# Attention block epilogue: normalisation kept at the block's last head, transposes and gating moved into the next block's head loop

A Trainium2 kernel in Tile, reviewed for correctness before it was run.

## The reference

~~~python
import jax, jax.numpy as jnp
from jax import lax
import numpy as np
D_MODEL = 1024
BATCH = 1
SEQ = 2048
DEPTH = 2
ATT_HEADS = 8
HEAD_DIM = 64
ATT_WIDTH = ATT_HEADS * HEAD_DIM
IDX_HEADS = 8
IDX_DIM = 64
TOPK_MAX = 256
Q_BLOCK = 128
CONV_WIDTH = D_MODEL // 2
CONV_KERNEL = 31
SHORT_WIDTH = D_MODEL
SHORT_KERNEL = 3
ROPE_THETA = 10000.0
EPS = 1e-6
EVEN_SPLIT = (ATT_WIDTH, HEAD_DIM, HEAD_DIM, IDX_HEADS * IDX_DIM, IDX_DIM, IDX_HEADS,
              ATT_WIDTH, 2 * CONV_WIDTH, CONV_WIDTH)
EVEN_IN = sum(EVEN_SPLIT)
EVEN_MIX = ATT_WIDTH + CONV_WIDTH
ODD_IN = 4 * SHORT_WIDTH
N_EVEN = (DEPTH + 1) // 2
N_ODD = DEPTH // 2
kernel_name = "hybrid_dsa_conformer_shortconv_trunk"
def _split(u, sizes):
    idx = np.cumsum(np.array(sizes))[:-1].tolist()
    return jnp.split(u, idx, axis=-1)
def rms_norm(x, g):
    xf = x.astype(jnp.float32)
    y = xf * lax.rsqrt(jnp.mean(xf * xf, axis=-1, keepdims=True) + EPS)
    return (y * g.astype(jnp.float32)).astype(x.dtype)
def layer_norm(x, g, b):
    xf = x.astype(jnp.float32)
    mu = jnp.mean(xf, axis=-1, keepdims=True)
    xc = xf - mu
    var = jnp.mean(xc * xc, axis=-1, keepdims=True)
    y = xc * lax.rsqrt(var + EPS) * g.astype(jnp.float32) + b.astype(jnp.float32)
    return y.astype(x.dtype)
def rope(x, pos):
    d = x.shape[-1]
    half = d // 2
    inv = ROPE_THETA ** (-jnp.arange(half, dtype=jnp.float32) / half)
    ang = pos.astype(jnp.float32)[..., None] * inv
    ang = ang.reshape(ang.shape[:2] + (1,) * (x.ndim - 3) + (half,))
    cos, sin = jnp.cos(ang), jnp.sin(ang)
    xf = x.astype(jnp.float32)
    x1, x2 = xf[..., :half], xf[..., half:]
    out = jnp.concatenate([x1 * cos - x2 * sin, x2 * cos + x1 * sin], axis=-1)
    return out.astype(x.dtype)
def causal_depthwise_conv(x, w):
    K, C = w.shape
    return lax.conv_general_dilated(
        x, w[:, None, :].astype(x.dtype), window_strides=(1,), padding=((K - 1, 0),),
        dimension_numbers=('NWC', 'WIO', 'NWC'), feature_group_count=C)
def dsa_attention(q, k, v, q_idx, k_idx, w_idx):
    Bn, S, H, dh = q.shape
    L = S
    topk = min(TOPK_MAX, L // 4)
    nb = S // Q_BLOCK
    kf, vf, kif = k.astype(jnp.float32), v.astype(jnp.float32), k_idx.astype(jnp.float32)
    key_pos = jnp.arange(L)
    def to_blocks(a):
        return a.reshape((Bn, nb, Q_BLOCK) + a.shape[2:]).swapaxes(0, 1)
    def block(args):
        qb, qib, wb, t = args
        dots = jnp.einsum('bqhd,bsd->bqhs', qib.astype(jnp.float32), kif)
        score = jnp.einsum('bqh,bqhs->bqs', wb.astype(jnp.float32), jax.nn.relu(dots))
        causal = key_pos[None, :] <= t[:, None]
        score = jnp.where(causal[None], score, -jnp.inf)
        _, sel = lax.top_k(score, topk)
        kg = jax.vmap(lambda kb, ib: kb[ib])(kf, sel)
        vg = jax.vmap(lambda vb, ib: vb[ib])(vf, sel)
        logits = jnp.einsum('bqhd,bqkd->bqhk', qb.astype(jnp.float32), kg) * (dh ** -0.5)
        valid = sel <= t[None, :, None]
        logits = jnp.where(valid[:, :, None, :], logits, -jnp.inf)
        p = jax.nn.softmax(logits, axis=-1)
        return jnp.einsum('bqhk,bqkd->bqhd', p, vg).astype(q.dtype)
    t_blocks = jnp.arange(S).reshape(nb, Q_BLOCK)
    out = lax.map(block, (to_blocks(q), to_blocks(q_idx), to_blocks(w_idx), t_blocks))
    return out.swapaxes(0, 1).reshape(Bn, S, H, dh)
def setup_inputs(seed: int = 0) -> dict:
    key = jax.random.key(seed)
    ks = jax.random.split(key, 16)
    def nrm(k, shape, s):
        return jax.random.normal(k, shape, jnp.float32) * s
    x = jax.random.normal(ks[0], (BATCH, SEQ, D_MODEL), jnp.float32)
    positions = jnp.tile(jnp.arange(SEQ, dtype=jnp.int32)[None, :], (BATCH, 1))
    norm_g = 1.0 + nrm(ks[1], (DEPTH, D_MODEL), 0.02)
    w_in_even = nrm(ks[2], (N_EVEN, D_MODEL, EVEN_IN), D_MODEL ** -0.5)
    w_out_even = nrm(ks[3], (N_EVEN, EVEN_MIX, D_MODEL), EVEN_MIX ** -0.5)
    conv_b_w = nrm(ks[4], (N_EVEN, CONV_KERNEL, CONV_WIDTH), CONV_KERNEL ** -0.5)
    conv_b_bias = nrm(ks[5], (N_EVEN, CONV_WIDTH), 0.02)
    conv_ln_g = 1.0 + nrm(ks[6], (N_EVEN, CONV_WIDTH), 0.02)
    conv_ln_b = nrm(ks[7], (N_EVEN, CONV_WIDTH), 0.02)
    w_in_odd = nrm(ks[8], (N_ODD, D_MODEL, ODD_IN), D_MODEL ** -0.5)
    conv_c_w = nrm(ks[9], (N_ODD, SHORT_KERNEL, SHORT_WIDTH), SHORT_KERNEL ** -0.5)
    w_out_odd = nrm(ks[10], (N_ODD, SHORT_WIDTH, D_MODEL), SHORT_WIDTH ** -0.5)
    final_g = 1.0 + nrm(ks[11], (D_MODEL,), 0.02)
    return {"x": x, "positions": positions, "norm_g": norm_g,
            "w_in_even": w_in_even, "w_out_even": w_out_even,
            "conv_b_w": conv_b_w, "conv_b_bias": conv_b_bias,
            "conv_ln_g": conv_ln_g, "conv_ln_b": conv_ln_b,
            "w_in_odd": w_in_odd, "conv_c_w": conv_c_w, "w_out_odd": w_out_odd,
            "final_g": final_g}
def even_layer(h, pos, w_in, w_out, cb_w, cb_bias, ln_g, ln_b):
    Bn, S, _ = h.shape
    u = h @ w_in
    q, k, v, qi, ki, wi, gate_a, glu_b, gate_b = _split(u, EVEN_SPLIT)
    q = rope(q.reshape(Bn, S, ATT_HEADS, HEAD_DIM), pos)
    k = rope(k, pos)
    qi = rope(qi.reshape(Bn, S, IDX_HEADS, IDX_DIM), pos)
    ki = rope(ki, pos)
    wi = wi * (IDX_HEADS ** -0.5 * IDX_DIM ** -0.5)
    a = dsa_attention(q, k, v, qi, ki, wi).reshape(Bn, S, ATT_WIDTH)
    a = a * jax.nn.silu(gate_a)
    g_lin, g_gate = jnp.split(glu_b, 2, axis=-1)
    c = g_lin * jax.nn.sigmoid(g_gate)
    c = causal_depthwise_conv(c, cb_w) + cb_bias
    c = jax.nn.silu(layer_norm(c, ln_g, ln_b))
    c = c * jax.nn.silu(gate_b)
    return jnp.concatenate([a, c], axis=-1) @ w_out
def odd_layer(h, w_in, conv_w, w_out):
    u = h @ w_in
    b_gate, c_gate, xin, gate = jnp.split(u, 4, axis=-1)
    y = b_gate * causal_depthwise_conv(c_gate * xin, conv_w)
    return (y * jax.nn.silu(gate)) @ w_out
def reference(x, positions, norm_g, w_in_even, w_out_even, conv_b_w, conv_b_bias,
              conv_ln_g, conv_ln_b, w_in_odd, conv_c_w, w_out_odd, final_g):
    for l in range(DEPTH):
        h = rms_norm(x, norm_g[l])
        i = l // 2
        if l % 2 == 0:
            x = x + even_layer(h, positions, w_in_even[i], w_out_even[i], conv_b_w[i],
                               conv_b_bias[i], conv_ln_g[i], conv_ln_b[i])
        else:
            x = x + odd_layer(h, w_in_odd[i], conv_c_w[i], w_out_odd[i])
    return rms_norm(x, final_g)
_drawn_inputs = setup_inputs
def setup_inputs(seed=0):
    import zlib
    import numpy as np
    out = dict(_drawn_inputs(seed))
    spreads = {}
    factors = {'conv_b_bias': 4.48, 'conv_ln_g': 7.015, 'conv_ln_b': 8.0, 'final_g': 2.827}
    for name, (base, spread) in spreads.items():
        noise = np.random.default_rng([zlib.crc32(name.encode()), seed]).standard_normal(out[name].shape)
        drawn = base * np.exp(spread * noise) if base else spread * noise
        out[name] = __import__('jax').numpy.asarray(drawn.astype(out[name].dtype))
    for name, factor in factors.items():
        out[name] = (out[name] * factor).astype(out[name].dtype)
    return out
~~~

## The kernel before

This version passed the check below.

Parts that the change does not touch are left out, as marked.

~~~python
import math
from contextlib import ExitStack
from statistics import NormalDist
import numpy as np
import concourse.bass as bass
import concourse.tile as tile
from concourse import mybir
from concourse.masks import make_identity
from concourse._compat import with_exitstack
FP32 = mybir.dt.float32
F16 = mybir.dt.float16
BF16 = mybir.dt.bfloat16
I32 = mybir.dt.int32
AF = mybir.ActivationFunctionType
ALU = mybir.AluOpType
PSUM = bass.MemoryType.PSUM
DRAM = bass.MemoryType.DRAM
P = 128
S = 2048
D = 1024
KD = D // P
NB = S // P
CH = 512
NCH = S // CH
TT = CH // P
H = 8
HD = 64
CW = 512
NJ = CW // P
CK = 31
TOPK = 256
EPS = 1e-6
NEG = -1e30
FAR = -3e38
TINY = 2.0 ** -119
TARGET = 248.5
SLACK = 57.0
NCOUNT = 7
NCAND = 16
NWT = 2
LOOK = 2
ALONE = 1
ATR = 3.5
CE, CX, CN0, CNR, R0, R1, R2 = 1.5, 3.0, 1.0, 0.85, 1.65, 1.65, 2.3
ORDER = ('ggqgqg', 'ggqgqg', 'gggg', 'qq')
EX = 1
TQ, TP = 2, 4
NA, NB1, KE, LG = 9, 7, 2, 1
SX = 2.0 ** 5
SW = 2.0 ** 8
SQ = 2.0 ** 4
SM = 2.0 ** 4
SY = 2.0 ** 2
UN = 1.0 / (SX * SW)
WT = 256
T_K, T_QI, T_KI, T_Q, T_GLU, T_GA, T_GB, NTE = 0, 1, 2, 3, 5, 9, 11, 13
NTW = D // WT
OFF = {}
# ... lines 59 to 62 left out
NPAR = _n
TAB_INV, TAB_Z, TAB_G, TAB_IDX, NTAB = 0, 64, 64 + NB, 64 + 2 * NB, 64 + 2 * NB + 18
@with_exitstack
def trunk_kernel(ctx: ExitStack, tc: tile.TileContext, xT, pos, wE, woE, wO, woO, par, tab, outT):
    nc = tc.nc
    V, A, G, T, SP = nc.vector, nc.scalar, nc.gpsimd, nc.tensor, nc.sync
    PL0, STK = G, V
    PRI = None
    XG = (1, 3, 5, 7)
    XLV, STV, RPV = 1, 1, 0
    const = ctx.enter_context(tc.tile_pool(name="const", bufs=1))
    dram = ctx.enter_context(tc.tile_pool(name="dram", bufs=1, space=DRAM))
    par_sb = const.tile([P, NPAR], FP32, name="par_sb")
    tab_sb = const.tile([P, NTAB], FP32, name="tab_sb")
# ... lines 77 to 79 left out
    id32 = const.tile([P, P], FP32, name="id32")
    id16 = const.tile([P, P], F16, name="id16")
    ones = const.tile([P, P], FP32, name="ones")
    inv512 = const.tile([P, P], FP32, name="inv512")
    wi = const.tile([P, NB, H], FP32, name="wi")
    bad = const.tile([P, NB], FP32, name="bad")
    cwt = const.tile([P, NJ, CK], FP32, name="cwt")
    zpad = const.tile([P, CK - 1], FP32, name="zpad")
    k_dr = dram.tile([P, 2, S], F16, name="k_dr")
    v_dr = dram.tile([P, NB, 2, HD], F16, name="v_dr")
    q_dr = [dram.tile([P, H, P], F16, name=f"q_dr{b}") for b in range(NB)]
    ga_dr = [dram.tile([P, 4, P], FP32, name=f"ga_dr{b}") for b in range(NB)]
    sc_dr = {b: dram.tile([P, (b + 1) * P], FP32, name=f"sc_dr{b}") for b in range(TT, NB)}
    mb_dr = {b: dram.tile([P, (b + 1) * P], BF16, name=f"mb_dr{b}") for b in range(2, NB)}
    cg_dr = [dram.tile([P, CK - 1 + S], FP32, name=f"cg_dr{j}") for j in range(NJ)]
    ma_dr = dram.tile([P, 2, 4, CH], F16, name="ma_dr")
    gb_dr = [dram.tile([P, NJ, CH], FP32, name=f"gb_dr{c}") for c in range(NCH)]
    mc_dr = dram.tile([P, 2, NJ, CH], F16, name="mc_dr")
    xs_dr = [dram.tile([P, 2, KD, CH], F16, name=f"xs_dr{c}") for c in range(NCH)]
    wp = ctx.enter_context(tc.tile_pool(name="wp", bufs=NWT))
    stg = ctx.enter_context(tc.tile_pool(name="stg", bufs=2))
    xp = ctx.enter_context(tc.tile_pool(name="xp", bufs=2))
    w_dr = {}
    URGENT = {(wE.tensor.name, t) for t in (T_K, T_QI, T_KI)}
    state = {"mm": None, "gate": None, "first": None, "stage": None, "scanned": False}
    def paced(ins):
        if state["gate"] is not None:
            tc.add_manual_dep(ins.ins, state["gate"].ins.name, mybir.DependencyInfo(mybir.DependencyClass.NoSync, mybir.DependencyReason.DATA), reason="pace")
# ... lines 108 to 122 left out
    def newton_rsqrt(pool, a, shape, tag, steps=3):
        r = pool.tile(shape, FP32, name=f"{tag}_r")[:, 0:a.shape[1]]
        t = pool.tile(shape, FP32, name=f"{tag}_t")[:, 0:a.shape[1]]
# ... lines 126 to 135 left out
    def row_diag(pool, ps_pool, sq, inv_n, out_scale, n=TT):
        st = ps_pool.tile([P, CH], FP32, name="ps_m")
        for i in range(n):
            T.matmul(out=st[:, i:i + 1], lhsT=sq[:, i * P:(i + 1) * P], rhs=ones[:, 0:1], start=True, stop=True)
        a = pool.tile([P, TT], FP32, name="rs_a")[:, 0:n]
        V.tensor_scalar(out=a, in0=st[:, 0:n], scalar1=inv_n, scalar2=EPS, op0=ALU.mult, op1=ALU.add)
        r = newton_rsqrt(pool, a, [P, TT], "rs")[:, 0:n]
        dg = pool.tile([P, TT, P], FP32, name="rs_d", bufs=1)
        state["rstd"] = V.scalar_tensor_tensor(out=dg[:, 0:n, :], in0=id32.rearrange("p (o t) -> p o t", o=1).broadcast_to([P, n, P]), scalar=out_scale,
                                               in1=r.rearrange("p (i o) -> p i o", o=1).broadcast_to([P, n, P]), op0=ALU.mult, op1=ALU.mult)
        return dg
    def spread(ps_pool, dg, n=TT):
        rb = ps_pool.tile([P, CH], FP32, name="ps_m")
        paced(T.matmul(out=rb[:, 0:n * P], lhsT=ones, rhs=dg[:, 0:n, :].rearrange("p i t -> p (i t)"), start=True, stop=True))
        return rb
    def square_into(pool, acc, t, first, eng, tile=None):
# ... lines 152 to 154 left out
        s = tile() if tile else pool.tile([P, CH], FP32, name="sq", bufs=1)
        s = s[:, 0:t.shape[1]]
        A.activation(out=s, in_=t, func=AF.Square)
        paced(eng.tensor_tensor(out=acc, in0=acc, in1=s, op=ALU.add))
    def split(out_hi, out_lo, src, eng=V):
        A.copy(out=out_hi, in_=src)
# ... lines 161 to 168 left out
    def weight(pool, stage_pool, src, t):
        key = (src.tensor.name, t)
        wt = pool.tile([P, 2, KD, WT], F16, name="wt")
# ... lines 172 to 174 left out
        w_dr[key] = dram.tile([P, 2, KD, WT], F16, name=f"w_{key[0]}_{t}")
        for q in range(4):
            ks = slice(2 * q, 2 * q + 2)
            st = state["stage"]() if state["stage"] else stage_pool.tile([P, 2, WT], FP32, name="w_stage")
            SP.dma_start(out=st, in_=src[t, :, ks, :])
            if key in URGENT:
                A.activation(out=wt[:, 0, ks, :], in_=st, func=AF.Copy, scale=SW)
                paced(V.scalar_tensor_tensor(out=wt[:, 1, ks, :], in0=st, scalar=SW, in1=wt[:, 0, ks, :], op0=ALU.mult, op1=ALU.subtract))
            else:
                A.activation(out=st, in_=st, func=AF.Copy, scale=SW)
# ... lines 185 to 188 left out
    GATES = ((T_GB, 0), (T_GB, 1), (T_GA, 0), (T_GA, 1))
# ... lines 190 to 202 left out
    def conv_norm(c, pool, aux, ps_pool, sink, sums=None):
        cv = pool.tile([P, NJ, CH], FP32, name="cv")
        s = pool.tile([P, CH], FP32, name="cn_s")
        cb, lng, lnb = pr("cb"), pr("lg"), pr("lb")
        for j in range(NJ):
            ci = pool.tile([P, CK - 1 + CH], FP32, name="cin")
            SP.dma_start(out=ci, in_=cg_dr[j][:, c * CH:c * CH + CK - 1 + CH])
            out = cv[:, j, :]
            acc = sums() if sums else out
            paced(A.activation(out=acc, in_=ci[:, 0:CH], func=AF.Identity, scale=cwt[:, j, 0:1], bias=cb[:, j:j + 1]))
            for t in range(1, CK):
                ins = V.scalar_tensor_tensor(out=out if t == CK - 1 else acc, in0=ci[:, t:t + CH], scalar=cwt[:, j, t:t + 1], in1=acc, op0=ALU.mult, op1=ALU.add)
                if t % 8 == 1:
                    paced(ins)
                if t % 8 == 0:
                    yield
# ... lines 219 to 222 left out
        mu = ps_pool.tile([P, CH], FP32, name="ps_m")
        T.matmul(out=mu, lhsT=inv512, rhs=s, start=True, stop=True)
        ssq = pool.tile([P, CH], FP32, name="cn_q")
# ... lines 226 to 233 left out
        for j in range(NJ):
# ... lines 235 to 237 left out
            th = pool.tile([P, CH], FP32, name="cn_s")
            A.activation(out=th, in_=x, func=AF.Tanh, scale=0.5)
            V.scalar_tensor_tensor(out=x, in0=th, scalar=1.0, in1=x, op0=ALU.add, op1=ALU.mult)
            gb = pool.tile([P, CH], FP32, name="cn_q")
# ... lines 242 to 245 left out
    def general(scs, get):
# ... lines 247 to 271 left out
        for n, b in enumerate(bl):
            W = (b + 1) * P
# ... lines 274 to 281 left out
    LSC = HD ** -0.5 / (SQ * SQ)
    SEG, SSEG = 1024, 512
    def attention(blocks, tiles, scores, context, vv, eng, look, sink):
        group = tiles["av"]
        def begin(b):
            W = (b + 1) * P
            qs = tiles["qs"]()
            SP.dma_start(out=qs, in_=q_dr[b])
            mb = tiles["mb"]()[:, 0:W]
            if b < 2:
                G.memset(mb, 0.0)
                G.affine_select(out=mb[:, b * P:W], in_=mb[:, b * P:W], pattern=[[-1, P]], compare_op=ALU.is_ge, fill=NEG, base=0, channel_multiplier=1)
            else:
                SP.dma_start(out=mb, in_=mb_dr[b])
            return {"b": b, "qs": qs, "mb": mb, "ss": tiles["ss"]()}
        def weights_of(blk, h):
            b, mb = blk["b"], blk["mb"]
            W = (b + 1) * P
            m2 = tiles["m2"]()
            last, segs = None, []
            for si, s0 in enumerate(range(0, W, SSEG)):
                w = min(SSEG, W - s0)
                ps = scores(h, blk["qs"], s0, w)
                lg = tiles["lg"]()[:, 0:w]
                V.tensor_tensor_reduce(out=lg, in0=ps[:, 0:w], in1=mb[:, s0:s0 + w], scale=-LSC,
                                       scalar=-FAR if last is None else last, op0=ALU.add, op1=ALU.min, accum_out=m2[:, si:si + 1])
                last = m2[:, si:si + 1]
                segs.append((s0, w, lg))
            parts = []
            for si, (s0, w, e) in enumerate(segs):
                n = w // P
                A.activation(out=e, in_=e, func=AF.Exp, bias=last, scale=-1.0, accum_out=blk["ss"][:, h, si:si + 1])
                pp = tiles["pp"]()[:, 0:2 * w]
                A.copy(out=pp[:, 0:w], in_=e)
                eng.tensor_tensor(out=pp[:, w:2 * w], in0=e, in1=pp[:, 0:w], op=ALU.subtract)
                pt = tiles["pt"]()[:, 0:2 * n, :]
                SP.dma_start_transpose(out=pt, in_=pp)
                parts += [(s0 // P + t, pt[:, t, :], pt[:, n + t, :]) for t in range(n)]
            return parts
        def values_of(blk, h, parts):
            b, i = blk["b"], h % group
            if i == 0:
                state["av"] = context()
            if h == 0:
                blk["an"] = tiles["a"]()
                blk["ga"] = tiles["ga"]()
                SP.dma_start(out=blk["ga"], in_=ga_dr[b])
            av, an = state["av"], blk["an"]
            for kt, hi, lo in parts:
                if b < TT:
                    T.matmul(out=av, lhsT=hi, rhs=vv[:, kt, 0, :], start=kt == 0, stop=False)
                    T.matmul(out=av, lhsT=hi, rhs=vv[:, kt, 1, :], start=False, stop=False)
                    T.matmul(out=av, lhsT=lo, rhs=vv[:, kt, 0, :], start=False, stop=kt == b)
                    continue
                order = ((hi, 2 * HD), (lo, HD)) if kt == 0 else ((lo, HD), (hi, 2 * HD))
                for n, (p, w) in enumerate(order):
                    ins = T.matmul(out=av[:, i, 0:w], lhsT=p, rhs=vv[:, kt].rearrange("p a d -> p (a d)")[:, 0:w], start=kt + n == 0, stop=kt == b and n == 1)
                    if kt + n == 0:
                        paced(ins)
            if b < TT:
                A.copy(out=an[:, h, :], in_=av)
            elif i == group - 1:
                part = an[:, h - i:h + 1, :]
                A.copy(out=part, in_=av[:, :, 0:HD])
                V.tensor_tensor(out=part, in0=av[:, :, HD:2 * HD], in1=part, op=ALU.add)
        def end(blk):
            b, an, ss = blk["b"], blk["an"], blk["ss"]
            ns = -(-(b + 1) * P // SSEG)
            rc = tiles["rc"]()
            if ns > 1:
                V.tensor_reduce(out=rc, in_=ss[:, :, 0:ns], axis=mybir.AxisListType.X, op=ALU.add)
                V.reciprocal(out=rc, in_=rc)
            else:
                V.reciprocal(out=rc, in_=ss[:, :, 0])
            V.tensor_scalar(out=rc, in0=rc, scalar1=SM / SQ, scalar2=None, op0=ALU.mult)
            V.tensor_tensor(out=an, in0=an, in1=rc.rearrange("p (h o) -> p h o", o=1).broadcast_to([P, H, HD]), op=ALU.mult)
            tp = tiles["tp"]()
            af = an.rearrange("p h d -> p (h d)")
            for n in range(4):
                T.transpose(out=tp[:, n, :], in_=af[:, n * P:(n + 1) * P], identity=id32)
            at2 = tiles["a2"]()
            V.tensor_tensor(out=at2, in0=tp, in1=blk["ga"], op=ALU.mult)
            sink(b, at2)
        waiting = []
        def retire():
            blk, h, parts = waiting.pop(0)
            values_of(blk, h, parts)
            if h == H - 1:
                end(blk)
        for b in blocks:
            blk = begin(b)
            for h in range(H):
                waiting.append((blk, h, weights_of(blk, h)))
                if len(waiting) > look:
                    retire()
                yield
        while waiting:
            retire()
            yield
    with ExitStack() as es:
        csp = es.enter_context(tc.tile_pool(name="csp", bufs=1))
        e1 = es.enter_context(tc.tile_pool(name="e1", bufs=2))
        p0 = es.enter_context(tc.tile_pool(name="p0", bufs=2))
        cvp = es.enter_context(tc.tile_pool(name="cvp", bufs=1))
        at0 = es.enter_context(tc.tile_pool(name="at0", bufs=2))
        tk = es.enter_context(tc.tile_pool(name="tk", bufs=2))
        scp = es.enter_context(tc.tile_pool(name="scp", bufs=1))
        ps_p = es.enter_context(tc.tile_pool(name="ps_p", bufs=2, space=PSUM))
        ps_i = es.enter_context(tc.tile_pool(name="ps_i", bufs=2, space=PSUM))
        ps_t = es.enter_context(tc.tile_pool(name="ps_t", bufs=1, space=PSUM))
        ps_m = es.enter_context(tc.tile_pool(name="ps_m", bufs=1, space=PSUM))
        cos1 = csp.tile([P, NB, 32], FP32, name="cos1")
        sin1 = csp.tile([P, NB, 32], FP32, name="sin1")
        ki = csp.tile([P, 2, S], F16, name="ki")
        tiny = csp.tile([P, S], FP32, name="tiny")
        def load_x(c, k, t):
            SP.dma_start(out=t, in_=xT[k * P:(k + 1) * P, c * CH:(c + 1) * CH])
            return t
        def x_tile(c, k):
            t = p0.tile([P, CH], FP32, name="x_in", bufs=2)
            return load_x(c, k, t)
        def stats(c, held=None):
            eng = V if c <= STV else G
            acc = p0.tile([P, CH], FP32, name="ssum", bufs=1)
            for k in range(KD):
                x = held[k] if held else x_tile(c, k)
                square_into(p0, acc, x, k == 0, eng, (lambda: e1.tile([P, CH], FP32, name="th")) if c <= 1 else None)
            return acc
        def normalize(c, acc):
            g0 = pr("g0")
            rb = row_rstd(p0, ps_m, acc, 1.0 / D, SX)
            xh = xp.tile([P, KD, CH], F16, name="xh")
            xl = xp.tile([P, KD, CH], F16, name="xl")
            for k in range(KD):
                t = x_tile(c, k)
                V.scalar_tensor_tensor(out=t, in0=t, scalar=g0[:, k:k + 1], in1=rb, op0=ALU.mult, op1=ALU.mult)
                split(xh[:, k, :], xl[:, k, :], t, V if c <= XLV else G)
            SP.dma_start(out=xs_dr[c][:, 0], in_=xh)
            SP.dma_start(out=xs_dr[c][:, 1], in_=xl)
            return xh, xl
        def first_normalize(c, acc, held):
            g0 = pr("g0")
            rb = row_rstd(p0, ps_m, acc, 1.0 / D, SX)
            xh = xp.tile([P, KD, CH], F16, name="xh")
            xl = xp.tile([P, KD, CH], F16, name="xl")
            state["gate"] = state["rstd"]
            if c == 0:
                state["rstd0"] = state["rstd"]
            def then(ins):
                paced(ins)
                state["gate"] = ins
            def lo(k):
                if k in XG:
                    G.tensor_tensor(out=xl[:, k, :], in0=held[k], in1=xh[:, k, :], op=ALU.subtract)
                else:
                    then(V.tensor_tensor(out=xl[:, k, :], in0=held[k], in1=xh[:, k, :], op=ALU.subtract))
            for k in range(KD):
                then(V.scalar_tensor_tensor(out=held[k], in0=held[k], scalar=g0[:, k:k + 1], in1=rb, op0=ALU.mult, op1=ALU.mult))
                A.copy(out=xh[:, k, :], in_=held[k])
                if k > 0:
                    lo(k - 1)
            lo(KD - 1)
            state["normed"] = state["gate"]
            state["gate"] = None
            for z, t in enumerate((xh, xl)):
                SP.dma_start(out=xs_dr[c][:, z], in_=t)
            return xh, xl
        def reload(c):
            xh = xp.tile([P, KD, CH], F16, name="xh")
            xl = xp.tile([P, KD, CH], F16, name="xl")
            for k in range(0, KD, 4):
                SP.dma_start(out=xh[:, k:k + 4, :], in_=xs_dr[c][:, 0, k:k + 4])
                SP.dma_start(out=xl[:, k:k + 4, :], in_=xs_dr[c][:, 1, k:k + 4])
            return xh, xl
        def setup():
            make_identity(nc, id32)
            V.tensor_copy(out=id16, in_=id32)
            V.memset(ones, 1.0)
            V.memset(inv512, 1.0 / CW)
# ... lines 461 to 468 left out
        def angles(posi):
            posf = p0.tile([P, NB], FP32, name="posf", bufs=1)
            V.tensor_copy(out=posf, in_=posi)
            inv = tab_sb[:, TAB_INV:TAB_INV + 32]
            tp = 2.0 * math.pi
            parts = []
            rest = tp
            for bits in (5, 13, 21):
                v = math.floor(rest * 2.0 ** bits) / 2.0 ** bits
                parts.append(v)
                rest -= v
            parts.append(float(np.float32(rest)))
            av = [e1.tile([P, 1024], FP32, name="relu").rearrange("p (n b f) -> p n b f", n=2, f=32) for _ in range(2)]
            ang, an, w, a2 = av[0][:, 0], av[0][:, 1], av[1][:, 0], av[1][:, 1]
            def reduce_angle(t, n, w=None):
                eng = G if w is not None else V
                eng.tensor_scalar(out=n, in0=t, scalar1=1.0 / tp, scalar2=0.0, op0=ALU.mult, op1=ALU.add)
                eng.tensor_scalar(out=n, in0=n, scalar1=1.0, scalar2=12582912.0, op0=ALU.mult, op1=ALU.add)
                eng.tensor_scalar(out=n, in0=n, scalar1=1.0, scalar2=-12582912.0, op0=ALU.mult, op1=ALU.add)
# ... lines 488 to 493 left out
            G.tensor_tensor(out=ang, in0=inv.rearrange("p (o f) -> p o f", o=1).broadcast_to([P, NB, 32]),
                            in1=posf.rearrange("p (b o) -> p b o", o=1).broadcast_to([P, NB, 32]), op=ALU.mult)
            reduce_angle(ang, an, w)
            state["gate"] = state["normed"]
            paced(V.tensor_scalar(out=a2, in0=ang, scalar1=math.pi / 2, scalar2=None, op0=ALU.add))
            state["gate"] = None
            reduce_angle(a2, an)
            reduce_angle(ang, w)
            for t, dst in ((a2, cos1), (ang, sin1)):
                V.tensor_scalar(out=t, in0=t, scalar1=3.1415925, scalar2=-3.1415925, op0=ALU.min, op1=ALU.max)
                A.activation(out=dst, in_=t, func=AF.Sin)
        def first_natural(t, wt, xs, sink):
            ps = [ps_p.tile([P, 2, WT], FP32, name="ps_p")[:, 0, :] for _ in range(2)]
            wide = ps_i.tile([P, 2, 2, WT], FP32, name="ps_i")
# ... lines 508 to 514 left out
            for pair in range(2):
                u = e1.tile([P, 2, 4, HD], FP32, name="u")
# ... lines 517 to 520 left out
        def natural(t, c, xs, n, sink):
            if c == 0 and t == T_K:
                return first_natural(t, first_wt, xs, sink)
            wt = weight(wp, stg, wE, t)
            for pair in range(2):
                ps = ps_p.tile([P, 2, WT], FP32, name="ps_p")
# ... lines 527 to 530 left out
                u = e1.tile([P, 2, 4, HD], FP32, name="u")
# ... lines 532 to 534 left out
        def rope(u, b, nh):
            rot = e1.tile([P, 2, 4, HD], FP32, name="rot")
            tm = e1.tile([P, 2, 4, HD], FP32, name="rope_t", bufs=1)
# ... lines 538 to 558 left out
        def turn(stk):
            tp = ps_t.tile([P, 2, 4, P], F16, name="ps_t")
            sv = stk.rearrange("p z h a d -> p z h (a d)")
            for z in range(2):
                for h in range(4):
                    T.transpose(out=tp[:, z, h, :], in_=sv[:, z, h, :], identity=id16)
            return tp.rearrange("p z h t -> p h z t")
        def turn_into(out, stk, at, n):
            for z in range(2):
                SP.dma_start_transpose(out=out[:, :, z, :], in_=stk[:, z, at:at + n].rearrange("p h a d -> p (h a d)"))
        def new_stk():
            return e1.tile([P, 2, 4, 2, HD], F16, name="stk")
        def project(c, xs):
            qst = csp.tile([P, H, CH], F16, name="qst")
# ... lines 573 to 576 left out
            def sink_k(c, pair, u):
                b = c * TT + 2 * pair
                rot = rope(u, b, 4)
                vs = e1.tile([P, 2, 2, HD], F16, name="vs", bufs=1)
# ... lines 581 to 585 left out
                kst = e1.tile([P, 2, 2, P], F16, name="kst", bufs=1)
# ... lines 587 to 589 left out
                else:
                    tp = turn(stk)
                    A.copy(out=qdst(pair, 0, 2), in_=tp[:, 0:2])
                    A.copy(out=kst, in_=tp[:, 2:4])
                SP.dma_start(out=k_dr[:, :, b * P:(b + 2) * P], in_=kst.rearrange("p a z t -> p a (z t)"))
            def sink_qi(c, pair, u):
# ... lines 596 to 602 left out
            def sink_ki(c, pair, u):
# ... lines 604 to 613 left out
                else:
                    tp = turn(stk)
                    A.copy(out=qdst(pair, 6, 2), in_=tp[:, 0:2])
                    A.copy(out=kd, in_=tp[:, 2:4])
            natural(T_K, c, xs, WT, sink_k)
            state["gate"] = state["rstd0"] if c == 0 else None
# ... lines 620 to 623 left out
        def queries(c, xs):
            for gi in range(2):
                def sink_q(c, pair, u):
# ... lines 627 to 630 left out
                    qs = e1.tile([P, 2, 4, P], F16, name="qs", bufs=1)
# ... lines 632 to 639 left out
        def index(c, qst, blocks):
            scs = {}
            first = cvp.tile([P, NJ, CH], FP32, name="cv") if c == 0 else None
            for i in blocks:
                b = c * TT + i
                W = (b + 1) * P
                if c == 0:
                    sc = first[:, i, 0:W]
                else:
                    sc = scp.tile([P, W], FP32, name=f"sc{i}", padded_shape=[P, (NB - TT + i + 1) * P])
                sm = tk.tile([P, 2], FP32, name=f"sm{i}")
                for sgi, s0 in enumerate(range(0, W, 1024)):
                    w = min(1024, W - s0)
                    for h in range(H):
                        ps = ps_i.tile([P, 1024], FP32, name="ps_i")
# ... lines 655 to 658 left out
                        rl = e1.tile([P, 1024], FP32, name="relu")
# ... lines 660 to 670 left out
        def select(c, scs):
            bl = sorted(scs)
            nb, b0 = len(bl), bl[0]
            def small(name, dt=FP32, bufs=2):
                return tk.tile([P, 2], dt, name=name, bufs=bufs)[:, 0:nb]
            mu, sg, sq = small("t_mu"), small("t_sg"), small("t_sq")
            for n, b in enumerate(bl):
                sc, sm, W = scs[b]
                junk = tk.tile([P, S], BF16, name="junk", bufs=1)
# ... lines 680 to 708 left out
            for it in range(NCOUNT):
                cn, d, t, xn = small("t_cn"), small("t_d", bufs=4), small("t_1"), small("t_x", bufs=4)
                for n, b in enumerate(bl):
                    sc, sm, W = scs[b]
                    if n in onV:
                        V.tensor_scalar(out=tk.tile([P, S], BF16, name="mb")[:, 0:W], in0=sc, scalar1=x[:, n:n + 1], scalar2=0.0, op0=ALU.is_ge, op1=ALU.add, accum_out=cn[:, n:n + 1])
                        continue
                    junk = tk.tile([P, S], BF16, name="junk", bufs=1)
# ... lines 717 to 737 left out
            cand = tk.tile([P, 2, NCAND + 1], FP32, name="t_cand")
            cn, Tt, Tn, j, j1 = small("t_cn"), small("t_T"), small("t_Tn"), small("t_j"), small("t_j1")
            pick = tk.tile([P, NCAND + 1], FP32, name="t_pick")
            slot = tab_sb[:, TAB_IDX:TAB_IDX + NCAND + 1]
            for n, b in enumerate(bl):
                sc, sm, W = scs[b]
                ge = tk.tile([P, S], BF16, name="mb")
                V.tensor_scalar(out=ge[:, 0:W], in0=sc, scalar1=x[:, n:n + 1], scalar2=0.0, op0=ALU.is_ge, op1=ALU.add, accum_out=cn[:, n:n + 1])
                parts = tk.tile([P, 2 * NCAND], FP32, name="t_parts")
                spans = [(s0, min(SEG, W - s0)) for s0 in range(0, W, SEG)]
                for k, (s0, w) in enumerate(spans):
                    mk = tk.tile([P, SEG], FP32, name="mk", bufs=1)[:, 0:w]
# ... lines 750 to 759 left out
            for n, b in enumerate(bl):
                sc, sm, W = scs[b]
                mb = tk.tile([P, S], BF16, name="mb")
# ... lines 763 to 767 left out
        def channels(c, xs):
            def chan(wt, half):
                ps = ps_p.tile([P, CH], FP32, name="ps_p")
# ... lines 771 to 773 left out
            for j in range(NJ):
                wt = weight(wp, stg, wE, T_GLU + j)
                pg = chan(wt, 1)
                th = e1.tile([P, CH], FP32, name="th")
# ... lines 778 to 782 left out
            new = lambda: e1.tile([P, CH], FP32, name="th")
            yield from gates(c, GATES[0:KE if c + 1 == NCH else 4], chan, new)
        def first_attention():
            kk = at0.tile([P, 2, CH], F16, name="kk0", bufs=1)
            vv = at0.tile([P, TT, 2, HD], F16, name="vv0", bufs=1)
            SP.dma_start(out=kk, in_=k_dr[:, :, 0:CH])
            SP.dma_start(out=vv, in_=v_dr[:, 0:TT])
            def sink(b, a2):
                hl = p0.tile([P, 2, 4, P], F16, name="sq", bufs=1)
                split(hl[:, 0], hl[:, 1], a2)
                SP.dma_start(out=ma_dr[:, :, :, b * P:(b + 1) * P], in_=hl)
            def scores(h, qs, s0, w):
                ps = ps_i.tile([P, 1024], FP32, name="ps_i") if state["scanned"] else ps_m.tile([P, CH], FP32, name="ps_m")
                for a in range(2):
                    ins = T.matmul(out=ps[:, 0:w], lhsT=qs[:, h, :], rhs=kk[:, a, 0:w], start=a == 0, stop=a == 1)
                    if a == 0:
                        paced(ins)
                return ps
            def context():
                return ps_m.tile([P, CH], FP32, name="ps_m")[:, 0:HD]
            tiles = {
                "av": 1,
                "qs": lambda: at0.tile([P, H, P], F16, name="qs0", bufs=1),
                "mb": lambda: at0.tile([P, CH], BF16, name="mb0", bufs=1),
                "ga": lambda: p0.tile([P, 4, P], FP32, name="x_in", bufs=2),
                "lg": lambda: at0.tile([P, CH], FP32, name="lg0"),
                "pp": lambda: at0.tile([P, 2 * CH], F16, name="pp0"),
                "pt": lambda: at0.tile([P, 2 * TT, P], F16, name="pt0"),
                "a": lambda: at0.tile([P, H, HD], FP32, name="a0", bufs=1),
                "a2": lambda: p0.tile([P, 4, P], FP32, name="x_in", bufs=2),
                "m2": lambda: at0.tile([P, 1], FP32, name="m20"),
                "ss": lambda: at0.tile([P, H, 1], FP32, name="ss0"),
                "rc": lambda: at0.tile([P, H], FP32, name="rc0"),
                "tp": lambda: ps_m.tile([P, 4, P], FP32, name="ps_m"),
            }
            yield from attention(range(TT), tiles, scores, context, vv, PL0, 1, sink)
        def select_all(c, scs):
            for b in scs:
                sc, sm, W = scs[b]
                G.affine_select(out=sc[:, b * P:W], in_=sc[:, b * P:W], pattern=[[-1, P]], compare_op=ALU.is_ge, fill=FAR, base=0, channel_multiplier=1)
            def get(name, w, dt):
                nm = {"eq": "mk", "junk": "mk", "mb": "mb"}.get(name, "s_" + name)
                return tk.tile([P, 2 * w if name == "eq" else w], dt, name=nm, bufs=2 if nm == "mb" else 1)
            general({b: scs[b][0] for b in scs}, get)
        posi = p0.tile([P, NB], I32, name="posi", bufs=1)
        raw = scp.tile([P, KD, WT], FP32, name="sc3", padded_shape=[P, KD, WT])
        def score_slot(i, n):
            return scp.tile([P, n, CH], FP32, name=f"sc{i}", padded_shape=[P, n, -(-(NB - TT + i + 1) * P // n)])
# ... lines 831 to 839 left out
        first_wt = wp.tile([P, 2, KD, WT], F16, name="wt")
# ... lines 841 to 845 left out
        w_dr[key] = dram.tile([P, 2, KD, WT], F16, name=f"w_{key[0]}_{key[1]}")
# ... lines 847 to 877 left out
        def conv_out(j, x):
            hl = p0.tile([P, 2, CH], F16, name="ssum", bufs=1)
# ... lines 880 to 893 left out
    mx = ctx.enter_context(tc.tile_pool(name="mx", bufs=1, reuse_waits="tile"))
    cvp2 = ctx.enter_context(tc.tile_pool(name="cvp2", bufs=1, reuse_waits="tile"))
    l1 = ctx.enter_context(tc.tile_pool(name="l1", bufs=2, reuse_waits="tile"))
    ps_w = ctx.enter_context(tc.tile_pool(name="ps_w", bufs=2, space=PSUM, reuse_waits="tile"))
    ps_n = ctx.enter_context(tc.tile_pool(name="ps_n", bufs=1, space=PSUM, reuse_waits="tile"))
    ps_c = ctx.enter_context(tc.tile_pool(name="ps_c", bufs=1, space=PSUM, reuse_waits="tile"))
    halo = const.tile([P, KD, 2], FP32, name="halo")
    G.memset(halo, 0.0)
    g1, gf, c3 = pr("g1"), pr("gf"), pr("c3")
    def mix(c):
        if c not in m:
            m[c] = mx.tile([P, KD, CH], F16, name="mh"), mx.tile([P, KD, CH], F16, name="ml")
        return m[c]
    def attend(c):
# ... lines 908 to 911 left out
        yield from attention(range(c * TT, (c + 1) * TT), tiles, scores, lambda: ps_v.tile([P, 4, 2 * HD], FP32, name="ps_v"), vv, G, LOOK, sink)
    def conv(c):
# ... lines 914 to 916 left out
        return conv_norm(c, cvp2, l1, ps_n, sink, lambda: ps_c.tile([P, CH], FP32, name="ps_c"))
    def out_even(c, mh, ml, x1, acc):
        for t in range(NTW):
            wt = weight(wp, stg, woE, t)
            for z in range(2):
                jt = 2 * t + z
                w = slice(z * P, (z + 1) * P)
                xi = l1.tile([P, CH], FP32, name="xi")
                SP.dma_start(out=xi, in_=xT[jt * P:(jt + 1) * P, c * CH:(c + 1) * CH])
                ps = ps_w.tile([P, CH], FP32, name="ps_w")
# ... lines 927 to 940 left out
    def halves():
        return xp.tile([P, KD, CH], F16, name="xh"), xp.tile([P, KD, CH], F16, name="xl")
    def norm_all(x1, rb):
        nh, nl = halves()
        for k in range(KD):
            xn = l1.tile([P, CH], FP32, name="xi")
# ... lines 947 to 949 left out
    def odd(nh, nl, yh, yl):
        def proj(wt, z):
            ps = ps_w.tile([P, CH], FP32, name="ps_w")
# ... lines 953 to 955 left out
        for jt in range(KD):
            wt = weight(wp, stg, wO, 2 * jt)
            pc = proj(wt, 0)
            cs = l1.tile([P, CH], FP32, name="cs", bufs=1)
            A.activation(out=cs, in_=pc, func=AF.Copy, scale=UN)
            px = proj(wt, 1)
            cx = l1.tile([P, 2 + CH], FP32, name="cx", bufs=1)
            A.copy(out=cx[:, 0:2], in_=halo[:, jt, :])
            V.scalar_tensor_tensor(out=cx[:, 2:2 + CH], in0=px, scalar=UN, in1=cs, op0=ALU.mult, op1=ALU.mult)
            y = l1.tile([P, CH], FP32, name="y")
# ... lines 966 to 974 left out
            th = l1.tile([P, CH], FP32, name="th1")
# ... lines 976 to 980 left out
    def out_odd(c, x1, yh, yl, parts=1):
        acc = l1.tile([P, CH], FP32, name="ssum", bufs=1)
        w = CH // parts
        for n in range(parts):
            tok = slice(n * w, (n + 1) * w)
            for t in range(NTW):
                wt = weight(wp, stg, woO, t if n % 2 == 0 else NTW - 1 - t)
                for z in range(2):
                    jt = 2 * (t if n % 2 == 0 else NTW - 1 - t) + z
                    zs = slice(z * P, (z + 1) * P)
                    ps = ps_w.tile([P, CH], FP32, name="ps_w")[:, 0:w]
# ... lines 992 to 997 left out
            for k in range(0, KD, parts):
                o = l1.tile([P, CH], FP32, name="y" if parts > 1 and k // parts % 2 else "xi").rearrange("p (z t) -> p z t", z=parts)
# ... lines 1000 to 1005 left out
    def rows():
        x1 = spare.pop() if spare else l1.tile([P, KD, CH], FP32, name="x1")
        return x1, l1.tile([P, CH], FP32, name="ssum", bufs=1)
# ... lines 1009 to 1015 left out
    def last_gates():
        xh, xl = held_last
        def chan(wt, z):
            ps = ps_w.tile([P, CH], FP32, name="ps_w")
# ... lines 1020 to 1022 left out
        yield from gates(NCH - 1, GATES[KE:], chan, lambda: l1.tile([P, CH], FP32, name="th1"))
    late = last_gates()
    x1, acc = rows()
    spare.append(l1.tile([P, KD, CH], FP32, name="x1"))
# ... lines 1027 to 1041 left out
    fl = const.tile([P, 1], FP32, name="fl")
    V.tensor_reduce(out=fl, in_=bad, axis=mybir.AxisListType.X, op=ALU.max)
    fps = ps_n.tile([P, CH], FP32, name="ps_m")
    state["gate"] = state["mm"]
    paced(T.matmul(out=fps[:, 0:1], lhsT=ones, rhs=fl, start=True, stop=True))
    state["gate"] = None
    fi = const.tile([P, 1], I32, name="fi")
    V.tensor_scalar(out=fi, in0=fps[:, 0:1], scalar1=0.5, scalar2=None, op0=ALU.is_gt)
    rv = nc.values_load(fi[0:1, 0:1], min_val=0, max_val=1)
    with tc.If(rv > 0):
        with tc.tile_pool(name="fb", bufs=1) as fb:
            for c in range(1, NCH):
                scs = {}
                for i in range(TT):
                    b = c * TT + i
                    scs[b] = fb.tile([P, S], FP32, name=f"f_sc{i}")[:, 0:(b + 1) * P]
                    SP.dma_start(out=scs[b], in_=sc_dr[b])
                general(scs, lambda n, w, dt: fb.tile([P, 2 * w if n == "eq" else w], dt, name=f"f_{n}"))
    kvp = ctx.enter_context(tc.tile_pool(name="kvp", bufs=1, reuse_waits="tile"))
    at = ctx.enter_context(tc.tile_pool(name="at", bufs=2, reuse_waits="tile"))
    ps_q = ctx.enter_context(tc.tile_pool(name="ps_q", bufs=3, space=PSUM, reuse_waits="tile"))
    ps_v = ctx.enter_context(tc.tile_pool(name="ps_v", bufs=1, space=PSUM, reuse_waits="tile"))
    kk = kvp.tile([P, 2, S], F16, name="kk")
    vv = kvp.tile([P, NB, 2, HD], F16, name="vv")
    SP.dma_start(out=kk, in_=k_dr)
    SP.dma_start(out=vv, in_=v_dr)
    def scores(h, qs, s0, w):
        ps = ps_q.tile([P, SSEG], FP32, name="ps_q")
        for a in range(2):
            ins = T.matmul(out=ps[:, 0:w], lhsT=qs[:, h, :], rhs=kk[:, a, s0:s0 + w], start=a == 0, stop=a == 1)
            if s0 + a == 0:
                paced(ins)
        return ps
    tiles = {
        "av": 4,
        "qs": lambda: at.tile([P, H, P], F16, name="qs_a"),
        "mb": lambda: at.tile([P, S], BF16, name="mb_a", bufs=1),
        "ga": lambda: at.tile([P, 4, P], FP32, name="ga_a", bufs=1),
        "lg": lambda: at.tile([P, SSEG], FP32, name="lg", bufs=8),
        "pp": lambda: at.tile([P, 2 * SSEG], F16, name="pp", bufs=4),
        "pt": lambda: at.tile([P, 2 * SSEG // P, P], F16, name="pt", bufs=8),
        "a": lambda: at.tile([P, H, HD], FP32, name="a_nat"),
        "a2": lambda: at.tile([P, 4, P], FP32, name="a_nat"),
        "m2": lambda: at.tile([P, S // SSEG], FP32, name="m2"),
        "ss": lambda: at.tile([P, H, S // SSEG], FP32, name="ss_a"),
        "rc": lambda: at.tile([P, H], FP32, name="rc_a"),
        "tp": lambda: ps_n.tile([P, 4, P], FP32, name="ps_m"),
# ... lines 1089 to 1119 left out
def kernel(x, positions, norm_g, w_in_even, w_out_even, conv_b_w, conv_b_bias, conv_ln_g, conv_ln_b,
# ... lines 1121 to 1123 left out
    def cols(v, n):
        return np.asarray(v).reshape(n, P).T
    def tiled(w, tiles):
        w = np.asarray(w)
        out = np.zeros((len(tiles), P, KD, WT), w.dtype)
        for n, pieces in enumerate(tiles):
            at = 0
            for a, b in pieces:
# ... lines 1132 to 1139 left out
    for j in range(KD):
        for a, b in ((1, 2), (0, 3)):
            odd.append([(a * D + j * P, a * D + (j + 1) * P), (b * D + j * P, b * D + (j + 1) * P)])
    flat = [[(t * WT, (t + 1) * WT)] for t in range(NTW)]
    norm_g = np.asarray(norm_g)
# ... lines 1145 to 1161 left out
    args = [nc.dram_tensor(n, a.shape, mybir.dt.from_np(a.dtype), kind="ExternalInput").ap() for n, a in arrays.items()]
    args.append(nc.dram_tensor("out_0_dram", (D, S), FP32, kind="ExternalOutput").ap())
# ... lines 1164 to 1168 left out
~~~

## The change

The end of each attention block is split in two. `end` still reduces the softmax sums and scales `an`. The four TensorE transposes, the gating multiply and the sink move to `hand_over`, which runs after head 1 of the following block has been retired. TensorE then has the next block's value matmuls to work on while VectorE normalises, instead of waiting for it before the transposes. The first transpose is also paced, and a final `hand_over` after the loop flushes the last block.

~~~diff
--- before.py
+++ after.py
@@ -354,21 +354,28 @@
             else:
                 V.reciprocal(out=rc, in_=ss[:, :, 0])
             V.tensor_scalar(out=rc, in0=rc, scalar1=SM / SQ, scalar2=None, op0=ALU.mult)
             V.tensor_tensor(out=an, in0=an, in1=rc.rearrange("p (h o) -> p h o", o=1).broadcast_to([P, H, HD]), op=ALU.mult)
-            tp = tiles["tp"]()
-            af = an.rearrange("p h d -> p (h d)")
+            blk["af"] = an.rearrange("p h d -> p (h d)")
+        def hand_over(blk):
+            b, af, tp = blk["b"], blk["af"], tiles["tp"]()
             for n in range(4):
-                T.transpose(out=tp[:, n, :], in_=af[:, n * P:(n + 1) * P], identity=id32)
+                ins = T.transpose(out=tp[:, n, :], in_=af[:, n * P:(n + 1) * P], identity=id32)
+                if n == 0:
+                    paced(ins)
             at2 = tiles["a2"]()
             V.tensor_tensor(out=at2, in0=tp, in1=blk["ga"], op=ALU.mult)
             sink(b, at2)
         waiting = []
+        ended = []
         def retire():
             blk, h, parts = waiting.pop(0)
             values_of(blk, h, parts)
+            if h == 1 and ended:
+                hand_over(ended.pop())
             if h == H - 1:
                 end(blk)
+                ended.append(blk)
         for b in blocks:
             blk = begin(b)
             for h in range(H):
                 waiting.append((blk, h, weights_of(blk, h)))
@@ -377,8 +384,9 @@
                 yield
         while waiting:
             retire()
             yield
+        hand_over(ended.pop())
     with ExitStack() as es:
         csp = es.enter_context(tc.tile_pool(name="csp", bufs=1))
         e1 = es.enter_context(tc.tile_pool(name="e1", bufs=2))
         p0 = es.enter_context(tc.tile_pool(name="p0", bufs=2))
~~~

## The check

The check is the build for the chip, then a run in the instruction-level simulator with its race detector on. The run must end, and the outputs must be finite and agree with the reference within bounds. The ways it can end:

A. it passes
B. a data race: two accesses to the same memory (SBUF, PSUM or DRAM) that nothing orders, a PSUM bank conflict among them
C. a semaphore race: a wait that different increments can meet, or an increment or clear that is not ordered with a wait and can change what the wait sees
D. deadlock or hang: instructions wait on each other for ever, whether the build finds the cycle, the simulator stops, or the run times out
E. NaN or inf turns up in an output or on the way
F. wrong values: finite, but they differ from the reference by more than the check allows
G. a read of memory that was never written or still holds another tile's data, or an access out of bounds
H. the build refuses the kernel: no space, an operand or instruction that the hardware rules do not allow, or a check of the builder such as low-precision accumulation
I. the chip stops the program with an error

## The review, before the run

**Order after the change.** `retire` handles (b+1, 0), then (b+1, 1), and only then calls `hand_over` for block b. By that point `values_of(b+1, 0)` has run `blk["an"] = tiles["a"]()`, `blk["ga"] = tiles["ga"]()` and the `ga` load. Both heads have also written the new `an`. Block b's `an` and `ga` must therefore outlive the first writes of block b+1's tiles. Both callers of `attention` need their slots recounted.

**First attention, `a0`.** The line is `"a": lambda: at0.tile([P, H, HD], FP32, name="a0", bufs=1)`.
- Block 1's first write is `A.copy(out=an[:, h, :], in_=av)` at head 0. It needs block 0's slot.
- That slot is released only after block 0's transposes read `af`.
- Those transposes write `tp`, which is `ps_m.tile([P, 4, P], FP32, name="ps_m")` from a pool with `bufs=1`.
- `context()` uses the same tag, and block 1's head 0 and head 1 `av` tiles are first written before `tp`.
- Head 0's `av` holds the single bank until the `A.copy` reads it, and that copy waits for `a0`.

The cycle is copy → `a0` release → transposes → `ps_m` → head 0's `av` release → copy. Tiles of one tag keep their code order, so the scheduler cannot move `tp` ahead.

**First attention, `x_in`.** Both `ga` and `a2` are `p0.tile([P, 4, P], FP32, name="x_in", bufs=2)`. Before the change, one block needed two: `ga` and then `a2`. Now the order is `ga(0)`, `ga(1)`, `a2(0)`.
- `ga(0)` is read by the very `tensor_tensor` that makes the first write of `a2(0)`, so its slot cannot be free then.
- `ga(1)` is read only in block 1's `hand_over`, which comes later.
- Three tiles are live on two slots, and other users of `x_in` only add pressure. This is a second, independent cycle.

No edited line changes a buffer count. Block 0 is followed by blocks 1 to 3 in `range(TT)`, so the delayed path is taken. The `b < TT` branch in `values_of` matches only this caller's `av` shape, so this path is live.

**Later attention.** `a_nat` has two slots for `an` and `a2`. Old `an` and new `an` fill both, but old `an` is released after the transposes, before `a2` is first written, so this fits. `ga_a` has `bufs=1`; the new `ga` load waits for the old gating multiply. Nothing in the old `hand_over` depends on that load, so it is late but not cyclic. `tp` comes from `ps_n`, not from the context pool `ps_v`, so the `ps_m` cycle does not arise here.

**Other points checked.**
- `ended` holds at most one block: appended at head 7, popped at the next block's head 1, flushed after the loop.
- `blk["af"]` is a view of the normalised `an`, set in `end`, so data order follows from tile dependencies.
- `paced(ins)` adds an edge to an earlier gate instruction, as existing matmuls do.
- Yield counts are unchanged. The last `hand_over` runs after the final yield, so a consumer must exhaust the generator.
- Shapes, dtypes and arithmetic are unchanged, so there is no new numerical risk.
- Races are unlikely, because Tile generates the semaphores from tile accesses.

**Least trusted place.** The unchanged tile table in `first_attention`: `a0` with one slot, and `x_in` with two slots shared by `ga` and `a2`. Slot cycles are found when the kernel is built, so the failure should come before any simulation.

Chances: A 4%, B 1%, C 0.5%, D 91%, E 0.5%, F 1%, G 1%, H 1%, I 0%.

Forecast: D

## The result

The version deadlocked.

~~~text
DeadlockException: Deadlock detected!
Tile w_stage_14921 (needed by I-14922, InstDMACopy from kernel.py::179) is waiting for a slot of tag 'w_stage' (without tag= or offset=, a tile's tag is its name) of pool 'stg' (bufs=2); all of that tag's slots are held by w_stage_14911, w_stage_14916.
Tile qs0_6007 (needed by I-6008, InstDMACopy from kernel.py::289) is waiting for a slot of tag 'qs0' (without tag= or offset=, a tile's tag is its name) of pool 'at0' (bufs=1); all of that tag's slots are held by qs0_5578.
Tile mb0_6009 (needed by I-6010, InstDMACopy from kernel.py::295) is waiting for a slot of tag 'mb0' (without tag= or offset=, a tile's tag is its name) of pool 'at0' (bufs=1); all of that tag's slots are held by mb0_5580.
Tile ps_m_5703 (needed by I-5704, InstMatmult from kernel.py::805) is waiting for a slot of tag 'ps_m' (without tag= or offset=, a tile's tag is its name) of pool 'ps_m' (bufs=1); all of that tag's slots are held by ps_m_5619.
Tile a0_5620 (needed by I-5629, InstTensorCopy from kernel.py::342) is waiting for a slot of tag 'a0' (without tag= or offset=, a tile's tag is its name) of pool 'at0' (bufs=1); all of that tag's slots are held by a0_5224.
Tile cin_10430 (needed by I-10431, InstDMACopy from kernel.py::209) is waiting for a slot of tag 'cin' (without tag= or offset=, a tile's tag is its name) of pool 'cvp2' (bufs=1); all of that tag's slots are held by cin_9950.
If the tiles on a line above must be live at the same time, raise bufs= for their tag or give some of them another tag.
  line 1172, in kernel: with tile.TileContext(nc, schedule_with_timeline_sim=True) as tc:
~~~

## The repair

A later version passed the same check. Against the failing version:

~~~diff
--- before.py
+++ after.py
@@ -363,21 +363,21 @@
                 if n == 0:
                     paced(ins)
             at2 = tiles["a2"]()
             V.tensor_tensor(out=at2, in0=tp, in1=blk["ga"], op=ALU.mult)
             sink(b, at2)
         waiting = []
         ended = []
         def retire():
             blk, h, parts = waiting.pop(0)
+            if ended:
+                hand_over(ended.pop())
             values_of(blk, h, parts)
-            if h == 1 and ended:
-                hand_over(ended.pop())
             if h == H - 1:
                 end(blk)
                 ended.append(blk)
         for b in blocks:
             blk = begin(b)
             for h in range(H):
                 waiting.append((blk, h, weights_of(blk, h)))
                 if len(waiting) > look:
                     retire()
~~~

## Why

**The fault.** In the failing version `retire` calls `values_of` first and hands over the previous block only at `if h == 1 and ended:`. For the first attention, block 1 therefore begins to write its `av` and `an` tiles before block 0's transposes stand in the code. Those transposes are the last readers of block 0's `a0`, a tag with `bufs=1`.

**Code order at the first boundary.** `first_attention` passes a look-ahead of 1, and each of its blocks has at most 512 keys, so one score tile per head.

1. Adding block 1's head 1 retires block 1's head 0. `context()` makes an `av` tile of tag `ps_m`, and `tiles["a"]()` makes `an` next. The adjacent numbers ps_m_5619 and a0_5620 match these two calls.
2. Line 342, `A.copy(out=an[:, h, :], in_=av)`, reads that `av` and makes the first write of the new `an`. This is I-5629.
3. The next call of `weights_of`, for head 2, asks `scores` for a tile. Line 805 is the matmul in `scores`, so this is ps_m_5703.
4. Retiring head 1 makes another `av` and only then calls `hand_over`, whose `tp` is again of tag `ps_m`.

The block numbers follow from the message. mb0_6009 is filled by the load on line 295, the branch for `b >= 2`. Every boundary has the same shape, so the first one must be where it stops. That makes qs0_6007 block 2's, qs0_5578 block 1's, a0_5620 block 1's and a0_5224 block 0's.

**The cycle.**
- I-5629 cannot start: a0_5620 needs the slot that a0_5224, made earlier, still holds.
- a0_5224 is released only after block 0's transposes.
- The transposes need `tp`. It comes after ps_m_5703 and head 1's `av` in the order of its tag, and the pool `ps_m` has one slot.
- That slot is held by ps_m_5619, which is released only once I-5629 has read it.

The lines for `qs0` and `mb0` are consequences. Block 2's tiles wait for block 1's, whose remaining heads need `ps_m`.

**The repair.** Moving `if ended: hand_over(ended.pop())` ahead of `values_of(blk, h, parts)`, without the `h == 1` condition, removes the fault. Block 0's `tp` now precedes block 1's first `av`. The score tile of head 1 still comes before it, but that tile is read by the VectorE reduction and does not need `a0`. Block 0's `an` is read before block 1's `an` is first written. The order on `x_in` becomes `ga(0)`, `a2(0)`, `ga(1)`, as it was before the change. This is a cure: the order of slot use changed, and no check was relaxed. The split into `end` and `hand_over`, the paced first transpose and the final `hand_over(ended.pop())` all stay, and that version passed.

**Not settled.** No `x_in` line appears in the message. By the code, `ga(0)`, `ga(1)`, `a2(0)` on two slots would also block, but the instruction that first writes `a2(0)` depends on the stuck transposes, so the build never reached it. Raising only `a0` to two buffers would break the cycle above and leave that one; not run. The `w_stage` and `cin` lines look like later work held behind the stall, but the lines shown do not trace their links. Whether the later attention would have built with the hand-over at head 1 was not run.

## On a chip

The build stops with the deadlock, so no program reaches a chip. If the same waits were emitted anyway, the copy and the transposes would wait on each other for ever; the Trainium skill's "Debugging Trainium Hangs" lists an unsatisfiable set of dependencies among the causes of a hang; this was not run.

## The review in hindsight

The forecast and its cause were right. The step that decided it was "copy → `a0` release → transposes → `ps_m` → head 0's `av` release → copy", obtained by recounting slots in the tile table, which the diff does not touch. The message names both holders and the copy on line 342.

The queue on `ps_m` was listed incompletely. "block 1's head 0 and head 1 `av` tiles are first written before `tp`" leaves out the score tile of head 2, which lies between them and is the waiter the message prints. The conclusion is unaffected.

One statement is wrong for the later attention: "Both heads have also written the new `an`". There `"av": 4` makes the first write of `an` fall under `elif i == group - 1:`, at head 3, after the hand-over at head 1. So "Old `an` and new `an` fill both" does not describe the slots at that point. The finding that `a_nat` fits still stands.

The second cycle, on `x_in`, follows from the code, but the message does not show it.

## What to carry to other kernels

When the last read of a tile is moved later, past code that first writes the next tile of the same tag, recount the slots of every tag involved, for every caller that supplies its own tiles. List the first writes of each tag in code order, including scratch tiles such as scores that share the tag. If the delayed reader itself needs a slot of a tag all of whose slots are held by work that waits for that reader, the build will deadlock. Placing the delayed work just before the code that first writes the next tile in the slot it still holds can keep part of the delay without another buffer; the same recount is due there.
